# A change to a kernel

A Trainium2 kernel in Tile. Each change is traced through the code before it is run; then its result is given, and at the end why.

## The reference

~~~python
import jax, jax.numpy as jnp
from jax import lax
import numpy as np
D_MODEL = 1024
BATCH = 1
SEQ = 2048
DEPTH = 1
CHUNK = 64
POOL_WIDTH = D_MODEL // 2
POOL_GROUPS = 4
POOL_GROUP_DIM = POOL_WIDTH // POOL_GROUPS
POOL_WINDOWS = (2, 4, 8, 16)
CONV_WIDTH = D_MODEL // 2
CONV_K = 31
D_FF = 4 * D_MODEL
IN_COLS = POOL_WIDTH + 2 * CONV_WIDTH + 2 * D_MODEL
EPS = 1e-6
kernel_name = "hybrid_pool_conformer_conv_gated_block"
def rmsnorm(x, g):
    xf = x.astype(jnp.float32)
    y = xf * lax.rsqrt(jnp.mean(xf * xf, axis=-1, keepdims=True) + EPS)
    return (y * g.astype(jnp.float32)).astype(x.dtype)
def layernorm(x, g, b):
    xf = x.astype(jnp.float32)
    mu = jnp.mean(xf, axis=-1, keepdims=True)
    var = jnp.mean(jnp.square(xf - mu), axis=-1, keepdims=True)
    y = (xf - mu) * lax.rsqrt(var + EPS)
    return (y * g.astype(jnp.float32) + b.astype(jnp.float32)).astype(x.dtype)
def trailing_mean_minus_self(u, window):
    uf = u.astype(jnp.float32)
    c = jnp.cumsum(uf, axis=1)
    c_prev = jnp.pad(c, ((0, 0), (window, 0), (0, 0)))[:, : u.shape[1], :]
    count = jnp.minimum(jnp.arange(1, u.shape[1] + 1, dtype=jnp.float32), float(window))
    mean = (c - c_prev) / count[None, :, None]
    return (mean - uf).astype(u.dtype)
def pool_mixer(u, pool_w, pool_scale, w_pool_out):
    groups = jnp.split(u, POOL_GROUPS, axis=-1)
    pooled = jnp.stack([trailing_mean_minus_self(g, w) for g, w in zip(groups, POOL_WINDOWS)], axis=2)
    mixed = jnp.einsum('bsgc,gcd->bsgd', pooled, pool_w)
    mixed = mixed.reshape(u.shape) * pool_scale
    return mixed @ w_pool_out
def conformer_conv(glu_in, conv_w, conv_b, ln_g, ln_b, w_conv_out):
    a, gate = jnp.split(glu_in, 2, axis=-1)
    v = a * jax.nn.sigmoid(gate)
    rhs = conv_w.astype(v.dtype)[:, None, :]
    v = lax.conv_general_dilated(v, rhs, window_strides=(1,), padding=[(CONV_K - 1, 0)],
                                 dimension_numbers=('NWC', 'WIO', 'NWC'),
                                 feature_group_count=CONV_WIDTH) + conv_b
    v = layernorm(v, ln_g, ln_b)
    v = jax.nn.silu(v)
    return v @ w_conv_out
def setup_inputs(seed: int = 0) -> dict:
    key = jax.random.key(seed)
    ks = jax.random.split(key, 20)
    L, D = DEPTH, D_MODEL
    nrm = lambda k, shape, fan_in: jax.random.normal(k, shape, jnp.float32) * (fan_in ** -0.5)
    gain = lambda k, shape: 1.0 + 0.05 * jax.random.normal(k, shape, jnp.float32)
    return {
        "x": jax.random.normal(ks[0], (BATCH, SEQ, D), jnp.float32),
        "norm_mix_pre": gain(ks[1], (L, D)),
        "w_in": nrm(ks[2], (L, D, IN_COLS), D),
        "pool_w": nrm(ks[3], (L, POOL_GROUPS, POOL_GROUP_DIM, POOL_GROUP_DIM), POOL_GROUP_DIM),
        "pool_scale": gain(ks[4], (L, POOL_WIDTH)),
        "w_pool_out": nrm(ks[5], (L, POOL_WIDTH, D), POOL_WIDTH),
        "conv_w": nrm(ks[6], (L, CONV_K, CONV_WIDTH), CONV_K),
        "conv_b": 0.02 * jax.random.normal(ks[7], (L, CONV_WIDTH), jnp.float32),
        "conv_ln_g": gain(ks[8], (L, CONV_WIDTH)),
        "conv_ln_b": 0.02 * jax.random.normal(ks[9], (L, CONV_WIDTH), jnp.float32),
        "w_conv_out": nrm(ks[10], (L, CONV_WIDTH, D), CONV_WIDTH),
        "w_o": nrm(ks[11], (L, D, D), D),
        "norm_mix_post": gain(ks[12], (L, D)),
        "norm_mlp_pre": gain(ks[13], (L, D)),
        "w_up": nrm(ks[14], (L, D, D_FF), D),
        "w_down": nrm(ks[15], (L, D_FF, D), D_FF),
        "norm_mlp_post": gain(ks[16], (L, D)),
    }
def reference(x, norm_mix_pre, w_in, pool_w, pool_scale, w_pool_out, conv_w, conv_b,
              conv_ln_g, conv_ln_b, w_conv_out, w_o, norm_mix_post, norm_mlp_pre,
              w_up, w_down, norm_mlp_post):
    for l in range(DEPTH):
        h = rmsnorm(x, norm_mix_pre[l])
        proj = h @ w_in[l]
        u_pool, u_glu, g_a, g_b = jnp.split(
            proj, [POOL_WIDTH, POOL_WIDTH + 2 * CONV_WIDTH, POOL_WIDTH + 2 * CONV_WIDTH + D_MODEL], axis=-1)
        branch_a = pool_mixer(u_pool, pool_w[l], pool_scale[l], w_pool_out[l])
        branch_b = conformer_conv(u_glu, conv_w[l], conv_b[l], conv_ln_g[l], conv_ln_b[l], w_conv_out[l])
        merged = jax.nn.sigmoid(g_a) * branch_a + jax.nn.sigmoid(g_b) * branch_b
        x = x + rmsnorm(merged @ w_o[l], norm_mix_post[l])
        h = rmsnorm(x, norm_mlp_pre[l])
        f = jnp.square(jax.nn.relu(h @ w_up[l])) @ w_down[l]
        x = x + rmsnorm(f, norm_mlp_post[l])
    return x
_drawn_inputs = setup_inputs
def setup_inputs(seed=0):
    import zlib
    import numpy as np
    out = dict(_drawn_inputs(seed))
    spreads = {}
    factors = {'conv_b': 3.583, 'conv_ln_b': 6.818}
    for name, (base, spread) in spreads.items():
        noise = np.random.default_rng([zlib.crc32(name.encode()), seed]).standard_normal(out[name].shape)
        drawn = base * np.exp(spread * noise) if base else spread * noise
        out[name] = __import__('jax').numpy.asarray(drawn.astype(out[name].dtype))
    for name, factor in factors.items():
        out[name] = (out[name] * factor).astype(out[name].dtype)
    return out
~~~

## The kernel

This version passes the check below. Parts that the changes do not touch are left out, as marked.

~~~python
from contextlib import ExitStack, contextmanager, nullcontext
import concourse.bass as bass
import concourse.tile as tile
from concourse import mybir
from concourse._compat import with_exitstack
from concourse.masks import make_identity
F32 = mybir.dt.float32
F32R = mybir.dt.float32r
I32 = mybir.dt.int32
AF = mybir.ActivationFunctionType
ALU = mybir.AluOpType
NOSYNC = mybir.DependencyInfo(mybir.DependencyClass.NoSync, mybir.DependencyReason.SCHED_ONLY)
P = 128
D = 1024
SEQ = 2048
T = 512
TB = 1024
NB = SEQ // TB
DC = D // P
CPS = DC // 2
CW = 512
CC = CW // P
TAPS = 31
DFF = 4096
SLABS = DFF // D
WINDOWS = (2, 4, 8, 16)
HALO = 16
EPS = 1e-6
AHEAD = 260
URGENT = 1500
SQ = 2.0**-24
MAGIC = float(0x5F3759DF)
C_PRE = 0
C_PSC = 8
C_CB = 12
C_LG = 16
C_LB = 20
C_POST = 24
C_MPRE = 32
C_MPOST = 40
C_CNT = 48
C_CW = C_CNT + 4 * HALO
NCONST = C_CW + CC * TAPS
GLU, POOL, GA, GB = (((4, 2), (5, 3)), ((0, 1),), ((6, 8), (7, 9)), ((10, 12), (11, 13)))
# ... lines 45 to 50 stand in the diff
    return ap.bitcast(F32)
@with_exitstack
def block_kernel(
    ctx: ExitStack,
    tc: tile.TileContext,
    xt: bass.AP,
    w_in: bass.AP,
    w_pool: bass.AP,
    w_po: bass.AP,
    w_co: bass.AP,
    w_o: bass.AP,
    w_up: bass.AP,
    w_down: bass.AP,
    params: bass.AP,
    out: bass.AP,
):
    nc = tc.nc
    def pool(name, bufs, stack=ctx, **kw):
        return stack.enter_context(tc.tile_pool(name=name, bufs=bufs, **kw))
    PS = dict(space=bass.MemoryType.PSUM)
    p_const = pool("const", 1)
    p_dram = pool("dram", 1, space=bass.MemoryType.DRAM)
    p_sm = pool("psm", 2)
    p_wr = pool("pwr", 4)
    p_ws = pool("pws", 2)
    p_wh = pool("pwh", 3)
    p_wl = pool("pwl", 3)
    ps_mm = pool("psmm", 3, **PS)
    ps_rb = pool("psrb", 2, **PS)
    seq = [0]
    def nm(s):
        seq[0] += 1
        return f"{s}_{seq[0]}"
    def mk(pl, tag, dt=F32, shape=(P, TB)):
        return pl.tile(list(shape), dt, tag=tag, name=nm(tag))
    def dram(tag, shape=(P, TB), dt=F32):
        return p_dram.tile(list(shape), dt, tag=nm(tag), name=nm(tag))
    def two(ap):
        return ap.rearrange("p (c t) -> p c t", c=2)
    def per_token(ap):
        return ap.unsqueeze(1).to_broadcast([P, 2, T])
    def add(o, a, b):
        return nc.vector.tensor_tensor(o, a, b, op=ALU.add)
    def sub(o, a, b):
        return nc.vector.tensor_tensor(o, a, b, op=ALU.subtract)
    def mul(o, a, b):
        return nc.vector.tensor_tensor(o, a, b, op=ALU.mult)
    def load(o, src):
        return nc.sync.dma_start(o, src)
    def aside(o, src):
        return nc.gpsimd.dma_start(o, src)
    def store(o, src):
        return nc.scalar.dma_start(o, src)
    marks = {}
    def mark(i):
        marks[i.ins.engine] = i.ins
        return i
    def ordered(i):
        to = marks.get(mybir.EngineType.PE)
        if to is not None:
            tc.add_manual_dep(i.ins, to.name, NOSYNC, reason="main line")
        return i
    class InOrder:
        def __init__(self, *engines):
            self.engines, self.last = engines, {}
            self.skip()
        def skip(self):
            self.at = len(nc.cur_bb.bb.instructions)
        def __call__(self):
            for i in nc.cur_bb.bb.instructions[self.at :]:
                if i.engine in self.engines:
                    if i.engine in self.last:
                        tc.add_manual_dep(i, self.last[i.engine].name, NOSYNC, reason="in order")
                    self.last[i.engine] = i
            self.skip()
    @contextmanager
    def behind():
# ... lines 128 to 130 left out
        start = next(k for k in reversed(range(len(traced))) if traced[k] is last) + 1
        for i in traced[start:]:
            to = at.get(i.engine, at.get(mybir.EngineType.PE))
            if to is not None:
# ... lines 135 to 168 left out
    def split_w(src, n=TB, low=None, home=None):
# ... lines 170 to 172 left out
        if low is None:
# ... lines 174 to 178 left out
    def load_w(src, key):
        with tc.high_priority(offset=ahead[0]):
# ... lines 181 to 183 left out
            w = split_w(raw) if known is None else None
            if key is None:
                return w
        if w is None:
            with tc.high_priority(offset=260):
                w = split_w(raw, low=known)
        if known is None:
# ... lines 191 to 194 left out
    def flush():
# ... lines 196 to 198 left out
        later.clear()
# ... lines 200 to 203 left out
    def matmuls(ps, w, at, rhs, start=True, stop=True, main=True):
        order = passes(len(rhs))
        for n, (wp, k, xp) in enumerate(order):
# ... lines 207 to 229 left out
    def spans(ps):
        if isinstance(ps, tuple):
            return [(slice(q * T, (q + 1) * T), p) for q, p in enumerate(ps)]
        return [(slice(0, TB), ps)]
    def weight_parts(src, key, b, keep, raw):
# ... lines 235 to 265 left out
        def part(i):
            with tc.high_priority(offset=ahead[0]):
# ... lines 268 to 272 left out
            with tc.high_priority(offset=40):
                t = source(i)
                w = raw.pop(("w", i), None)
                if w is None and not ((key, i, "low") in kept and b):
                    w = split_w(t)
            if w is None:
                with tc.high_priority(offset=80):
# ... lines 280 to 286 left out
    def token_parts(ops, raw, pl, tag, tmp, order=(1, 2, 5, 6, 3, 7, 4)):
# ... lines 288 to 331 left out
    class Octet:
# ... lines 333 to 345 left out
        def run(self, i, then, bg):
            w, cells = self.w.pop(i, None) or self.weight(i), self.parts.need(i)
            if then is not None:
                self.parts.need(then)
            acc = {1: "x", 2: "z", 6: "x", 5: "y", 7: "x", 3: "y", 4: "x"}[i]
            if i in (1, 2, 5):
                self.ps[acc] = psum(self.lab)
            ps = self.ps[acc]
            product(ps, w, cells, start=i in (1, 2, 5), stop=i in (2, 3, 4))
            flush()
            if i == 1:
                self.s1 = self.held(ps)
                if self.s2 is not None:
                    self.sink(0, 0, self.s2, self.s1)
            elif i == 2 and self.s1 is None:
                self.s2 = self.held(ps)
            elif i == 2:
                self.sink(0, 0, ps, self.s1)
            elif i == 6:
                self.s6 = self.held(ps)
            elif i == 5:
                self.s5 = self.held(ps)
            elif i == 7:
                self.sink(1, 1, ps, self.s5)
            elif i == 3:
                self.sink(0, 1, ps, self.s6)
            else:
                self.sink(1, 0, ps, None)
            bg()
    LOOK, NORM = (4, 4, 4, 2, 2, 2, 2, 2, 2), (0, 1)
    class Plain:
        def __init__(self, src, key, parts, sink, lab):
            self.src, self.key, self.parts, self.sink, self.lab = src, key, parts, sink, lab
            self.raw, self.w, self.block = {}, {}, {}
        def get(self, q):
            self.raw[q] = mk(p_wr, "wr")
            load(self.raw[q], self.src[q])
        def part(self, job):
            t, k = job[1:]
            return (8, 3)[k] if t else ("u", k)
        def weight(self, m, t, k):
            q = 2 * m + k
            low = kept.get((self.key, (1, 2, "21", 4)[q], "low")) if t else None
            with tc.high_priority(offset=URGENT if not t else ahead[0]):
                if q not in self.raw:
                    self.get(q)
                w = split_w(self.raw.pop(q), low=low)
            if not t:
                kept[self.key, (1, 2, "21", 4)[q], "low"] = o = dram("kept")
                aside(o, f32(w[1]))
            return w
        def prepare(self, *job):
            self.w[job] = self.weight(*job)
        def run(self, job, then, bg):
            m, t, k = job
            w = self.w.pop(job, None) or self.weight(*job)
            cells = self.parts.need(self.part(job))
            if then is not None:
                self.parts.need(then)
            if k == 0:
                self.ps = psum(self.lab)
            product(self.ps, w, cells, start=k == 0, stop=k == 1)
            flush()
            bg()
            if k and t:
                self.sink(m, t, self.ps, None)
            elif k:
                self.block[m] = tr()
                mark(nc.scalar.copy(self.block[m], self.ps))
        def norm(self, m):
            o = self.block[m]
            mul(two(o), two(o), per_token(r0[0]))
            self.sink(m, 0, o, None)
    def run_first(o, p, bg, dve):
        jobs = [(o, (m, 1, k)) for m in (0, 1) for k in (0, 1)]
        jobs += [(p, i) for i in (5, 6, 3, 7, 4)]
        for n, (u, i) in enumerate(jobs[:-1]):
            v, j = jobs[min(n + LOOK[n], len(jobs) - 1)]
            u.run(i, v.part(j) if v is o else j, bg)
            if n in NORM:
# ... lines 426 to 440 stand in the diff
    def root_acc(st, ss, inv_n, at=0, start=None, stop=True):
        for g in range(G):
            nc.tensor.matmul(
                st[:, at + g : at + g + 1], ss[:, g * P : (g + 1) * P], inv_n,
                start=start is None or (start and g == 0), stop=stop, skip_group_check=True,
            )
    def root_psum():
        return mk(ps_rb, "rb", F32, (P, T))
    def idle(n, tile, to=None):
        for k in range(n):
            i = nc.tensor.matmul(
                tile.rearrange("p (g q) -> p g q", g=G),
                ones, ones.unsqueeze(1).to_broadcast([P, G, P]), start=True, stop=True,
            ).ins
            if to is not None and k == 0:
                tc.add_manual_dep(i, to.name, NOSYNC, reason="in order")
        return tile
    def root_pe(*ss, inv_n):
        st = root_psum()
        for t, s in enumerate(ss):
            root_acc(st, s, inv_n, t * G)
        return st[:, : len(ss) * G]
    def root_dve(st, q=None):
        n = st.shape[1]
        def sm(tag, dt=F32):
            return small(tag, n, dt)
        a = sm("sa")
        if q is None:
            nc.vector.tensor_scalar(a, st, EPS, None, op0=ALU.add)
        else:
            t = sm("s1")
            mul(t, st, q)
            t2 = sm("s2")
            mul(t2, t, q)
            nc.vector.tensor_scalar(a, t2, SQ**-2, EPS, op0=ALU.mult, op1=ALU.add)
        y = sm("sy", I32)
        nc.vector.tensor_scalar(y, a.bitcast(I32), -0.5, MAGIC, op0=ALU.mult, op1=ALU.add)
        y = f32(y)
        def step(op, x, c, z, tag, o=ALU.mult):
            r = sm(tag)
            nc.vector.scalar_tensor_tensor(r, x, c, z, op0=op, op1=o)
            return r
        h = sm("s1")
        mul(h, y, y)
        h2 = sm("s2")
        mul(h2, h, a)
        h = step(ALU.add, h2, -10.0 / 3.0, h2, "s1")
        y = step(ALU.add, h, 5.0, y, "sy")
        h = sm("s1")
        mul(h, y, y)
        h = step(ALU.mult, h, -0.5 * 0.375**3, a, "s2")
        y = step(ALU.add, h, 1.5 * 0.375, y, "sy")
        if q is not None:
            y2 = sm("sy")
            mul(y2, y, q)
            y = y2
        return y
    def root_short(a, scale):
        n = a.shape[1]
        def sm(tag, dt=F32):
            return small(tag, n, dt)
        def step(op, x, c, z, tag, o=ALU.mult):
            r = sm(tag)
            nc.vector.scalar_tensor_tensor(r, x, c, z, op0=op, op1=o)
            return r
        y = sm("sy", I32)
        nc.vector.tensor_scalar(y, a.bitcast(I32), -0.5, MAGIC, op0=ALU.mult, op1=ALU.add)
        y = f32(y)
        h = sm("s1")
        mul(h, y, y)
        h2 = sm("s2")
        mul(h2, h, a)
        h = step(ALU.add, h2, -10.0 / 3.0, h2, "s1")
        y = step(ALU.add, h, 5.0, y, "sy")
        h = sm("s1")
# ... lines 516 to 518 left out
    def spread_dve(y, tmp):
# ... lines 520 to 523 left out
        if tmp is None:
            return yh, yl
        dg = mk(*tmp, F32R)
        for i, part in enumerate((yh, yl)):
# ... lines 528 to 542 left out
    def spread_pe(dg, w=None, order=False):
# ... lines 544 to 554 left out
        for i in (0, 1):
            nc.tensor.matmul(
                rb, ones if w is None else w, dg[:, i * T : (i + 1) * T],
# ... lines 558 to 560 left out
    def spread_now(st, tmp):
        with tc.high_priority(offset=URGENT):
            return spread_pe(spread_dve(root_dve(st), tmp))
    def spread_steps(y, tmp, lag, got):
        halves = range(y.shape[1] // G)
        dgs = [spread_dve(y[:, t * G : (t + 1) * G], tmp) for t in halves]
        yield lag
        for t in halves:
# ... lines 569 to 573 left out
    class Squares:
        def __init__(self, tmp):
            self.tmp, self.ss = tmp, None
        def add(self, src, scale=1.0, own=False):
            sq = src if own else mk(*self.tmp)
            nc.scalar.activation(sq, src, AF.Square, scale=scale)
            if self.ss is None:
# ... lines 581 to 624 left out
    def first_half(o):
        with tc.high_priority(offset=URGENT):
# ... lines 627 to 665 left out
    def first_parts(ops, cells):
        for k in (0, 1):
            ops["u", k] = []
            for j in (0, 1):
                c = 2 * k + j
                hi, lo = mk(*BIG, F32R), mk(*BIG, F32R)
                with tc.high_priority(offset=URGENT):
# ... lines 673 to 707 left out
    def block_out(a, b):
        if b is None:
# ... lines 710 to 713 left out
    def glu(b, parts):
        def one(u):
            sg = {}
            def sink(m, t, ps, s):
                g = block_out(ps, s)
                if m == 0:
                    sg[t] = g if s is not None else tr()
# ... lines 721 to 733 left out
    def pool_in(b, parts):
        def sink(m, t, ps, s):
            o = block_out(ps, s)
            if o is ps:
# ... lines 738 to 743 left out
    def gate(b, parts, at, to, lab, keep):
        def one(u):
            def sink(m, t, ps, s):
                g = block_out(ps, s)
                o = tr() if g is ps else g
# ... lines 749 to 753 left out
    def conv_steps(b, groups, ahead=True):
# ... lines 755 to 759 left out
        for c in groups:
            if v is None:
# ... lines 762 to 786 left out
    def norm_steps(b, lag):
# ... lines 788 to 818 left out
        halves = [ss[:, t * T : (t + 1) * T] for t in (0, 1)]
        def got(t, rb):
            nc.scalar.copy(r[:, t * T : (t + 1) * T], rb)
        yield from inv_rms_steps(halves, inv_c, TR, lag, got)
# ... lines 823 to 843 left out
        raw = mk(p_wr, "wr")[:, :CW]
# ... lines 845 to 896 left out
    def fetch(d, b):
        with tc.high_priority(offset=60):
# ... lines 899 to 906 left out
    def ahead_by_one(keys, fetch_one, n=1):
        coming = []
        for i, k in enumerate(keys):
# ... lines 910 to 912 left out
    def branch_a(b, mixed, bg):
        def gate_of(k):
            sg = tr()
            with tc.high_priority(offset=150) if b else nullcontext():
# ... lines 917 to 919 left out
        for (c, t), sg in ahead_by_one(keys, gate_of, 2):
# ... lines 921 to 927 left out
            with tc.high_priority(offset=URGENT):
                mark(mul(sg, ps, sg))
            load(mad[b, c, t], sg)
            bg()
    def merge(b, bg, made=none):
        z = fetch(zd, b)
        merged = {}
        def gate_of(k):
            sg, ma = tr(), tr()
            with tc.high_priority(offset=100) if b else nullcontext():
                load(sg, sbd[(b, *k)])
                load(ma, mad[(b, *k)])
            return sg, ma
        keys = [(c, t) for c in range(CPS) for t in (0, 1)]
        for (c, t), (sg, ma) in ahead_by_one(keys, gate_of, 1 + b):
            if t == 0:
                w = load_w(w_co[c], ("co", c))
            ps = psum("B")
            for q in (0, 1):
                i = matmuls(ps[:, q * T : (q + 1) * T], w, CC * q, half(z, t))
            mark(i)
            flush()
            mark(mul(sg, ps, sg))
            if b:
                merged[c, t] = mk(*BIG)
                add(merged[c, t], sg, ma)
                made(merged, {(1, 1): 2, (2, 0): 1, (2, 1): 1, (3, 0): 1}.get((c, t), 0))
            else:
                add(sg, sg, ma)
                merged[c, t] = split(sg, *BIG)
            bg()
        return merged
    q2, floors = {}, {}
    def out_proj(b, merged, halves, bg, made, early=none):
        o, x, rbs = {}, {}, {}
        chain = None
        def make(c, t):
            mul(two(o[c, t]), two(o[c, t]), per_token(rbs[t]))
            add(x[c, t], x[c, t], o[c, t])
            aside(x1d[b, c, t], x[c, t])
            gained(o[c, t], x[c, t], C_MPRE, c)
            return o[c, t]
        raw = lazily(make)
        for ts in halves:
            sq = {t: Squares(TR) for t in ts}
            for c in range(CPS):
                ws = [load_w(w_o[c % 2, 2 * (c // 2) + i], ("wo", c, i)) for i in (0, 1)]
                for t in ts:
                    ps = psum("wo")
                    for i in (0, 1):
                        for k in (0, 1):
                            i_mm = matmuls(
                                ps[:, i * T : (i + 1) * T], ws[k], 4 * i,
                                cell_rhs([merged[2 * k + j, t] for j in (0, 1)]),
                                start=k == 0, stop=k == 1,
                            )
                    mark(i_mm)
                    flush()
                    o[c, t] = mk(*BIG)
                    sq[t].add(ps)
                    gained(o[c, t], ps, C_POST, c)
                    bg()
                    if (c, t) == (1, 1):
                        early()
                    if chain is not None:
                        with behind():
                            if next(chain, 0) == 0 and c >= 2:
                                made(raw, 2)
            for t in ts:
                for c in range(CPS):
                    x[c, t] = mk(*BIG)
                    aside(x[c, t], xt[b, c, t])
            def roots(ts=ts, sq=sq):
                def got(k, rb):
# ... lines 1002 to 1007 stand in the diff
                    next(g)
                yield 1
                drain(g)
            chain = roots()
        return chain
    WO = tuple((o, i) for i in ((1, 2),) for o in (0, 1) for i in (1, 2))
    WO += tuple((o, i) for i in (6, 7, 4, 5, 3) for o in (0, 1))
    def merged_parts(ops, cells):
        raw = lambda c, t: cells[c, t]
        t1, t2 = {}, {}
        def minus(a, b, home=TR):
            o = mk(*home)
            sub(o, a, b)
            return o
        def part(i, j, x):
            ops.setdefault(i, []).append(split(x, *BIG))
        J = (0, 1)
        for j in J:
            part(1, j, raw(j, 0))
            yield
        for j in J:
            t1[j] = minus(raw(j, 1), raw(j, 0), BIG)
        yield
        for j in J:
            part(2, j, raw(2 + j, 0))
            yield
        for j in J:
            t2[j] = minus(raw(2 + j, 1), t1[j], BIG)
            part(6, j, t2[j])
            yield
        for j in J:
            part(7, j, minus(raw(2 + j, 1), raw(j, 1)))
            yield
        for j in J:
            part(4, j, minus(raw(2 + j, 0), t2[j]))
            yield
        for j in J:
            part(5, j, t1[j])
            yield
        for j in J:
            part(3, j, raw(2 + j, 1))
            yield
    def out_weights(u):
        src, s = w_o[u], {}
        def get(q):
            t = mk(p_wr, "wr")
            load(t, src[q])
            return t
        def source(i):
            if i == 6:
                s[1], s[2] = fo(), fo()
                add(s[1], get(2), get(3))
                sub(s[2], s[1], get(0))
                return s[2]
            if i == 5:
                return s[1]
            if i == 3:
                sub(s[2], get(1), s[2])
                return s[2]
            if i == 7:
                t = mk(p_ws, "ws")
                sub(t, get(0), get(2))
                return t
            return get({1: 0, 2: 1, 4: 3}[i])
        low = {1: (u, 0), 2: (u, 1), 4: (u + 2, 1)}
        def part(i):
            with tc.high_priority(offset=AHEAD):
                known = kept[("wo", *low[i]), "low"] if i in low else None
                return split_w(source(i), low=known)
        return part
    def out_proj_2(b, cells, made):
        o, x, rbs = {}, {}, {}
        sq = {t: Squares(TR) for t in (0, 1)}
        weight = [out_weights(u) for u in (0, 1)]
# ... lines 1082 to 1088 left out
        raw = lazily(make)
# ... lines 1090 to 1092 left out
        def sink(c, t, p, s):
            o[c, t] = mk(*BIG)
            if s is not None:
                with tc.high_priority(offset=300):
# ... lines 1097 to 1104 left out
        def roots(t):
            def got(_, rb):
                rbs[t] = rb
            with tc.high_priority(offset=URGENT):
# ... lines 1109 to 1115 left out
        for n, (u, i) in enumerate(WO):
# ... lines 1117 to 1148 left out
    def mlp_scale(b, buf):
        st = None
        for t in (0, 1):
            sq = Squares(buf)
            for c in range(0, CPS, 2):
                x = [mk(*buf) for _ in (0, 1)]
                for i in (0, 1):
                    load(x[i], x1d[b, c + i, t])
                yield 2
                sq.add(x[0], own=True)
                sq.add(x[1], own=True)
            yield 1
            ss = sq.total()
            yield 3
            if st is None:
                st = root_psum()
            root_acc(st, ss, inv_d, t * G)
        yield 1
        if b:
            f = floors[b] = p_const.tile([P, G], F32, tag="floor", name="floor")
            nc.vector.tensor_scalar(
                f, st[:, :G], EPS, EPS**0.5 * SQ, op0=ALU.add, op1=ALU.mult
            )
            mul(f, f, f)
        r = root_dve(st[:, : 2 * G])
        q = p_const.tile([P, 2 * G], F32, tag=f"q{b}", name=f"q{b}")
        mul(q, r, r)
        for t in (0, 1):
            q2[b, t] = q[:, t * G : (t + 1) * G]
        yield
    def mlp_up(b, parts):
        def one(u):
            f, other = {}, {}
            late = (b and u >= 2) or u >= 4
            def fetch_other():
                h = u - SLABS
                for k, at in (
                    (("T3", (1, h, (0, 0))), ("T2", (1, h, "T1")), ("T4", (0, u, (0, 0))))
                    if u >= SLABS else (("T1", (0, u, (0, 0))),)
                ):
                    other[k] = fo()
                    load(other[k], fd[at])
            def sink(m, t, ps, s):
                o = tr()
                if s is not None:
                    mark(add(o, ps, s))
                    ps = o
                mark(nc.scalar.activation(o, ps, AF.Relu))
                nc.scalar.activation(o, o, AF.Square)
                f[m, t] = o
                def keep(i, cell, how=load):
                    fd[b, u, i] = dram("fd")
                    how(fd[b, u, i], cell)
                if (m, t) != (0, 1) or not late:
                    keep((m, t), o, store)
                if b and (m, t) == (0, 0):
                    for k, d in other.items():
                        if k == "T4":
                            sub(d, d, other["T2"])
                        else:
                            sub(d, o, d)
                        keep(k, d, aside)
                if len(f) == 3 and (1, 0) not in f:
                    d = tr()
                    sub(d, f[1, 1], f[0, 1])
                    keep("t3", d)
                    if late:
                        sub(f[0, 1], f[0, 1], f[0, 0])
                        keep("t1", f[0, 1])
                    if late:
                        e = f["e"] = tr()
                        add(e, d, f[0, 0])
                        keep("t2", e)
                if late and (m, t) == (1, 0):
                    h = tr()
# ... lines 1224 to 1230 stand in the diff
            yield from g
    class Lane:
        def __init__(self, rate, *gens):
            self.rate, self.gens, self.credit, self.wait = rate, list(gens), 0, 0
        def __call__(self):
            if self.wait:
                self.wait -= 1
                return
            self.credit += self.rate
            while self.credit >= 1 and self.gens:
                self.credit -= 1
                n = next(self.gens[0], 0)
                if n == 0:
                    self.gens.pop(0)
                    self.credit += 1
                elif n:
                    self.wait, self.credit = n - 1, 0
        def empty(self):
            with behind():
                for g in self.gens:
                    drain(g)
            self.gens = []
    lanes = []
    def bg():
        with behind():
            for lane in lanes:
                lane()
    def drain(gen):
        for _ in gen:
            pass
    def empty():
        for lane in lanes:
            lane.empty()
        lanes.clear()
    def run(*octets, **left):
        run_octets([o for group in octets for o in group], bg, **left)
    ahead[0] = 45
    cells0 = lazily(first_cell)
    parts = Parts(lambda ops: first_parts(ops, cells0))
    o1, o2 = glu(0, parts)
    first_half(o1)
    r = mk(p_ss, "r", F32, (P, W))[:, :TB]
    n0, n1 = (FirstNorm(t, r) for t in (0, 1))
    dve = InOrder(mybir.EngineType.DVE)
    def opening():
        act = InOrder(mybir.EngineType.Activation)
        idle(20, root_psum())
        with tc.high_priority(offset=URGENT):
            parts.step()
            o1.prepare(0, 0, 0)
            parts.need(("u", 0))
            parts.need(("u", 1))
            o1.prepare(0, 0, 1)
            n0.squares()
            o1.prepare(1, 0, 0)
            n1.squares()
        dve()
        o1.run((0, 0, 0), None, none)
        o1.run((0, 0, 1), None, none)
        with tc.high_priority(offset=URGENT):
            n0.sums()
            n0.root()
            o1.prepare(1, 0, 1)
            act()
            o2.prepare(1)
        dve()
        o1.run((1, 0, 0), None, none)
        with tc.high_priority(offset=URGENT):
            n0.spread()
            n1.sums()
            cells0(0, 0), cells0(1, 0)
            parts.need(1)
            n1.root()
        r0[0] = n0.r
        dve()
        o1.run((1, 0, 1), None, none)
        with tc.high_priority(offset=URGENT):
# ... lines 1308 to 1311 left out
        o2.run(1, None, none)
        with tc.high_priority(offset=URGENT):
# ... lines 1314 to 1317 left out
        o2.run(2, None, none)
        dve.skip()
        with tc.high_priority(offset=URGENT):
# ... lines 1321 to 1327 left out
    def then(f, o, at=4):
        was = o.run
        def run(i, *a):
            was(i, *a)
            if i == at:
                f()
        o.run = run
        return o
# ... lines 1336 to 1343 left out
    run_first(o1, then(lambda: lanes.append(stats), then(after_glu, o2, 6)), bg, dve)
    run(
        [then(more, pi)],
        gate(0, parts, 3, sad, "ga", "lows"),
        gate(0, parts, 5, sbd, "gb", "sums"),
        left=o2,
# ... lines 1350 to 1354 left out
    lanes.clear()
# ... lines 1356 to 1373 left out
    run(
        [then(pooling, then(parting, pi, 5))],
# ... lines 1376 to 1383 left out
    merged = merge(0, bg)
# ... lines 1385 to 1387 left out
    chain = out_proj(
        0, merged, ((0,), (1,)), bg, parts.some, lambda: fetched.extend(fetch_spread(mxd, 1))
    )
    lanes.clear()
# ... lines 1392 to 1438 left out
    octs = mlp_up(0, parts)
    then(faster, octs[1])
    run(octs)
# ... lines 1442 to 1447 left out
    SHARED, ALONE = (5, 6, 3, 7), (4,)
# ... lines 1449 to 1453 left out
    def weight_down(i, s, o, home=None):
# ... lines 1455 to 1465 left out
        with tc.high_priority(offset=AHEAD):
# ... lines 1467 to 1475 left out
    def token_cells(s, i, b, home=TR, hi_home=BIG):
# ... lines 1477 to 1486 left out
        with tc.high_priority(offset=AHEAD):
            cells = []
            for j in (0, 1):
# ... lines 1490 to 1493 left out
                if m is not None:
# ... lines 1495 to 1510 left out
    def down_product(s, i, b, w, cells):
        first = s == 0 or (s, i, b) == (1, *FILL[1:])
        for o in (0, 1):
# ... lines 1514 to 1520 left out
            bg()
# ... lines 1522 to 1547 left out
    class Finish:
# ... lines 1549 to 1559 left out
        def steps(self, lag, sooner=0):
            sq = Squares(FO)
            for c in self.order:
                while c not in self.ready:
                    yield 1
                with tc.high_priority(offset=sooner):
                    self.squares(sq, c)
                yield
            with tc.high_priority(offset=sooner):
# ... lines 1569 to 1595 left out
    def at_end(f, w, cells):
# ... lines 1597 to 1628 left out
        def sums(h, parts, st, start, stop):
            for n, part in enumerate(parts):
# ... lines 1631 to 1654 left out
        with tc.high_priority(offset=URGENT):
# ... lines 1656 to 1687 left out
            for k, n in enumerate(f.order[2:]):
# ... lines 1689 to 1697 left out
            for i, queue in enumerate((store, load)):
# ... lines 1699 to 1703 left out
    jobs = [(s, i, b) for i in SHARED for s in range(SLABS) for b in range(NB)]
    jobs += [(s, i, b) for b in range(NB) for i in ALONE for s in range(SLABS)]
    END = jobs[-SLABS:]
    FILL = (0, SHARED[-1], 0)
    jobs.remove(FILL)
# ... lines 1709 to 1711 left out
    def filler():
        s, i, b = FILL
        cells = fill.pop("cells")
        for o in (0, 1):
# ... lines 1716 to 1722 left out
            bg()
    LEVEL = ORDER
    def level_weight(part, p, n):
        with tc.high_priority(offset=AHEAD):
            t = mk(p_wr, "wr")
            o = {1: 2 * n, 2: 2 * (n + 2), 4: 2 * (n + 2) + 1}.get(p)
            load(t, level[part, p, n] if o is None else w_down[o, part - 1])
# ... lines 1730 to 1738 left out
    def level_loads(part, p, homes, units=range(SLABS)):
        with tc.high_priority(offset=AHEAD):
# ... lines 1741 to 1759 left out
            there = {}
            for k in NEED:
                if u + 1 < SLABS:
                    there[k] = get(u + 1, k)
                if k == 22:
                    t = mk(*(BIG if u % 2 else FO))
                    sub(t, here[22], here[12])
                    kept_as("V3", u + SLABS, t)
                elif k == 12:
                    sub(here[12], here[12], here[11])
                    kept_as("V1", u, here[12])
                elif k == 11:
                    sub(here[22], here[22], here[12])
                    kept_as("V2", u + SLABS, here[22])
                else:
                    sub(here[21], here[21], here[22])
                    kept_as("V4", u + SLABS, here[21])
                yield
            here = there
    def level_parts(los, sooner=AHEAD):
        with tc.high_priority(offset=sooner):
            return [parted(mk(*BIG, F32R), lo) for lo in los]
    sums_of, taken_of = {}, {}
    def level_product(p, w, cells):
        a = {1: "x", 2: "z", 6: "x", 7: "x", 4: "x", 5: "y", 3: "y"}[p]
        if p in (1, 2, 5):
            sums_of[a] = psum("down")
        ps = sums_of[a]
        for n in (0, 1):
            product(
                ps, w[n], cells[2 * n : 2 * n + 2],
                start=p in (1, 2, 5) and n == 0, stop=p in (2, 4, 3) and n == 1,
            )
            if n == 0:
                bg()
        with tc.high_priority(offset=AHEAD):
            if p in (1, 5, 6, 4):
                o = taken_of[p] = mk(*BIG)
                mark(nc.scalar.copy(o, ps))
                if p == 4:
                    c00[1, 0] = o
            else:
                of, k = {2: (1, (0, 0)), 7: (5, (1, 1)), 3: (6, (0, 1))}[p]
                c00[k] = taken_of[of]
                mark(add(c00[k], ps, c00[k]))
        bg()
    def level_half(p, n, w, cells):
        a = {1: "x", 2: "z", 6: "x", 7: "x", 4: "x", 5: "y", 3: "y"}[p]
        if p in (1, 2, 5) and n == 0:
            sums_of[a] = psum("down")
        ps = sums_of[a]
        product(
            ps, w, cells, start=p in (1, 2, 5) and n == 0, stop=p in (2, 4, 3) and n == 1
        )
        if n:
            k = {1: (0, 0), 2: (0, 0), 6: (0, 1), 3: (0, 1), 5: (1, 1), 7: (1, 1), 4: (1, 0)}[p]
            with tc.high_priority(offset=AHEAD):
                mark(add(c00[k], c00[k], ps))
            if p in (2, 3, 7, 4):
                fin[k[1], 0].ready[k[0]] = c00[k]
        bg()
    cells = {}
    merged = Parts(lambda ops: merged_parts(ops, cells))
    def made(whole, n):
        cells.update(whole)
        for _ in range(n):
            merged.step()
    cells.update(merge(1, none, made))
    parts = Parts(lambda ops: token_parts(ops, lambda c, t: parts.raw(c, t), *BIG, TR))
    chain = out_proj_2(1, merged, parts.some)
    lanes += [Lane(1, chain)]
    filler()
    octs = mlp_up(1, parts)
    then(lambda: lanes.extend([Lane(1, chain_of(level_weights(1, 0, fo), level_weights(1, 1, fo), scales()))]), octs[1], 1)
    got = []
# ... lines 1835 to 1841 stand in the diff
    here, coming = coming[0], coming[1:]
    for n, p in enumerate(LEVEL):
        with behind():
            if n + 1 < len(LEVEL):
                following = [level_weight(1, LEVEL[n + 1], k) for k in (0, 1)]
                there = level_parts(coming.pop(0))
            else:
                following = [weight_down(jobs[0][1], jobs[0][0], o) for o in (0, 1)]
            if n + 2 < len(LEVEL):
                coming.append(level_loads(1, LEVEL[n + 2], (BIG, TR, BIG, TR, BIG)[n]))
            else:
                coming.append(token_cells(*jobs[n + 2 - len(LEVEL)], BIG))
        level_product(p, w, here)
        w, here = following, there
    HALVES = [(p, n) for p in LEVEL for n in (0, 1)]
    at = next(n for n, job in enumerate(jobs) if job[1] in ALONE)
    PREPARE = (0, 3, 0)
    items = jobs[:at] + HALVES + jobs[at:]
    loads, split_of, weights = {}, {}, {}
    def loads_at(n):
        if n < len(items) and n not in loads:
            loads[n] = True
            if len(items[n]) == 3:
                split_of[n] = token_cells(*items[n], BIG if n < 4 else TR)
            else:
                p, h = items[n]
                loads[n] = level_loads(2, p, BIG if n % 4 < 2 else TR, range(2 * h, 2 * h + 2))
    def parts_at(n):
        if n < len(items) and len(items[n]) == 2 and n not in split_of:
            split_of[n] = level_parts(loads[n])
    for n in range(len(coming)):
        loads[n], split_of[n] = True, coming[n]
    for n, item in enumerate(items[:-SLABS]):
        if len(item) == 2:
            p, h = item
            if n == at:
                lanes += [Lane(2, fin[0, 1].steps(2), fin[1, 1].steps(2))]
            w = weights.pop(n)
            here = split_of.pop(n)
            with behind():
                for k in (n + 1, n + 2):
                    if k not in weights and k < at + len(HALVES):
                        weights[k] = level_weight(2, *items[k])
                for k in range(n + 1, n + 5):
                    if k < at + len(HALVES) + 1:
                        loads_at(k)
                for k in (n + 1, n + 2):
                    parts_at(k)
            level_half(p, h, w, here)
            continue
        s, i, b = item
        if item == (1, 3, 0):
            for o in (0, 1):
                t = fo()
                load(t, fill[o, 0])
                add(u[o, 0], u[o, 0], t)
        if item == PREPARE:
            lanes.append(Lane(1.2, chain_of(level_weights(2, 1, fo), level_cells())))
        if (s, i, b) == (0, ALONE[0], 0):
            lanes.append(Lane(3, fin[0, 0].steps(2, 150)))
        if n and (i in ALONE or b == 0 or (s, i) == FILL[:2]):
            w = [weight_down(i, s, o) for o in (0, 1)]
        here = split_of.pop(n)
        with behind() if n < 8 else nullcontext():
            for k in (n + 1, n + 2):
                loads_at(k)
            if at - 2 <= n < at:
                loads_at(n + 3)
            if n + 1 == at:
                parts_at(at)
                parts_at(at + 1)
                weights[at] = level_weight(2, *items[at])
        down_product(s, i, b, w, here)
    coming = [split_of[n] for n in range(len(items) - SLABS, len(items)) if n in split_of]
    end = []
    lanes.append(Lane(2, fin[1, 0].first_squares()))
    for n, (s, i, b) in enumerate(END):
# ... lines 1919 to 1927 left out
        bg()
    empty()
    at_end(fin[1, 0], w, end)
def kernel(**inputs):
# ... lines 1932 to 1942 left out
    def octets(w, which):
# ... lines 1944 to 1968 left out
    arrays = {
        "xt": g["x"].reshape(NB, 2, T, CPS, 2, P).transpose(0, 3, 1, 5, 4, 2).reshape(NB, CPS, 2, P, TB),
        "w_in": octets(g["w_in"], IN_OCTS),
# ... lines 1972 to 1974 left out
        "w_o": octets(g["w_o"], ((0, 2), (1, 3))),
        "w_up": octets(g["w_up"], up_octs),
        "w_down": np.concatenate([octets(w, ((0, 2), (1, 3))) for w in g["w_down"].reshape(4, D, D)]),
# ... lines 1978 to 1988 left out
~~~

## The check

Each version is built for the chip and then run in the instruction-level simulator with its race detector on. The run must end, and the outputs must be finite and agree with the reference within bounds. A version can fail by a data race, a semaphore race, a deadlock, NaN or inf, wrong values, a read of memory that it has not written, or a refusal by the build. The simulator fills memory that was never written with NaN and refuses most reads of bytes that still belong to an earlier tile. Tile gives a tile its slot at its first write; tiles of one tag take their slots in the order in which the code first writes them, while other ready work may be reordered; a deadlock over slots is found when the kernel is built.

## Change 1, to the kernel above

~~~diff
--- before.py
+++ after.py
@@ -45,6 +45,7 @@
 IN_OCTS = GLU + POOL + GA + GB
 START = ((0, 1), (0, 2), (1, 2), (1, 1), (0, 5), (0, 6), (0, 3), (0, 7))
 START += ((1, 6), (0, 4), (1, 5), (1, 7), (1, 3), (1, 4))
+START_2 = ((0, 1), (1, 1), (0, 2), (1, 2)) + START[4:]
 ORDER = (1, 2, 6, 5, 7, 3, 4)
 IDLE = (7, 5)
 def f32(ap):
@@ -426,15 +427,17 @@
                 dve.skip()
                 o.norm(NORM.index(n))
                 dve()
-    def run_octets(octets, bg, left=None):
-        jobs = [(octets[k], i) for k, i in START]
-        jobs += [(o, i) for o in octets[2:] for i in ORDER]
-        if left is not None:
-            jobs.insert(1, (left, 4))
+    def run_octets(octets, bg, left=None, start=START):
+        jobs = [(octets[k], i) for k, i in start]
+        jobs += [(o, i) for k, o in enumerate(octets) for i in ORDER if (k, i) not in start]
+        clear = {
+            max(jobs.index((octets[k], i)) for i in (1, 2) if (k, i) in start): octets[k]
+            for k in (1, 2) if (k, 2) in start
+        }
         for n, (o, i) in enumerate(jobs):
             o.run(i, jobs[min(n + (2 if n > 3 else 1), len(jobs) - 1)][1], bg)
-            if (o, i) == (octets[1], 1):
-                o.raw.clear()
+            if n in clear:
+                clear[n].raw.clear()
     G = T // P
     def small(tag, n, dt=F32):
         return mk(p_sm, tag, dt, (P, 2 * G))[:, :n]
@@ -1002,6 +1005,9 @@
                     rbs[ts[k]] = rb
                 with tc.high_priority(offset=URGENT):
                     ss = [sq[t].total() for t in ts]
+                if ts == halves[-1]:
+                    yield 1
+                with tc.high_priority(offset=URGENT):
                     st = root_pe(*ss, inv_n=inv_d)
                     y = root_dve(st)
                     g = spread_steps(y, None, 1, got)
@@ -1224,7 +1230,7 @@
                     sub(h, o, f["e"])
                     keep("t4", h)
             o = Octet(w_up, u, b, parts, sink, "up", "sums" if u < 2 else None)
-            return then(fetch_other, o, 2 if u == 1 else 1) if b else o
+            return then(fetch_other, o, 1) if b else o
         return [one(u) for u in range(2 * SLABS)]
     def chain_of(*gens):
         for g in gens:
@@ -1835,7 +1841,7 @@
     then(lambda: got.append(level_loads(1, LEVEL[0], BIG)), octs[-1], 5)
     then(lambda: got.append(level_loads(1, LEVEL[1], BIG)), octs[-1], 3)
     then(lambda: got.append(level_parts(got.pop(0), 40)), octs[-1], 7)
-    run(octs)
+    run(octs, start=START_2)
     empty()
     coming = got
     w = [level_weight(1, LEVEL[0], k) for k in (0, 1)]
~~~

### Trace

1. The hunks in order.
 - Hunk 1 adds `START_2`, a 14-job order that puts (1, 1) before (0, 2) and (1, 2).
 - Hunk 2 rewrites `run_octets`: a `start` argument, a filtered tail of jobs, a `clear` dictionary, and the loss of `jobs.insert(1, (left, 4))`. It touches the job list, `o.raw` and the PSUM accumulators of the octets.
 - Hunk 3 adds a `yield 1` in `roots` of `out_proj` for the last half, between the totals and `root_pe`.
 - Hunk 4 runs `fetch_other` after job 1 for octet u = 1 in place of job 2; it touches the `fo()` tiles and `fd` reads.
 - Hunk 5 passes `start=START_2` to the last `run(octs)`.

2. `START_2` coverage. `START[4:]` is (0,5), (0,6), (0,3), (0,7), (1,6), (0,4), (1,5), (1,7), (1,3), (1,4). With the four leading pairs, octet 0 has 1, 2, 5, 6, 3, 7, 4 and octet 1 has 1, 2, 6, 5, 7, 3, 4. All seven products occur once for each. The tail `if (k, i) not in start` adds nothing for k = 0, 1 and all seven of `ORDER` for k ≥ 2, the same set as `octets[2:]`. The list closes.

3. Does the order (1,1) before (1,2) break `Octet.run`? At i = 1, `self.s1 = self.held(ps)` is taken and `self.s2` should be None, so no sink runs. At i = 2 with `s1` set, `self.sink(0, 0, ps, self.s1)` runs. Octet 0 has always gone this way. The cell sink sees (0, 0) once, before 7, 3 and 4. This closes on the branch `elif i == 2`.

4. PSUM under `START_2`. `ps_mm` has 3 buffers of [128, 1024] fp32, two banks each. The first writes are 0x, 1x, 0z, 1z, 0y. 0x and 1x stay open until their job 4. 0z is released after its sink, then 1z takes that slot, then 0y. At most three are live, with 1y first written at (1,5), after (0,3) and (0,4) have ended octet 0's y and x. No accumulator needs a fourth slot.

5. The `clear` dictionary. For k = 1 under `START`, (1,2) is at index 2 and (1,1) at 3, so the maximum is 3, the same moment as the old test `(o, i) == (octets[1], 1)`. Under `START_2`, the indices are 1 and 3, so it is again 3. (2, 2) is in neither list, so k = 2 is skipped. In the call with `left=o2`, the old list would have had one more job at index 1; the new list and its indices agree with each other. This part closes.

6. The removed insertion. Who else runs job 4 of the octet handed in as `left`? `run_first` builds `jobs += [(p, i) for i in (5, 6, 3, 7, 4)]` and loops over `enumerate(jobs[:-1])`. There are 4 + 5 = 9 jobs, and indices 0 to 7 run. Index 7 is (p, 7). The job (p, 4) at index 8 is only a look-ahead target. The opening runs `o2.run(1, None, none)` and `o2.run(2, None, none)`. So the seven products of `o2` are 1, 2, 5, 6, 3, 7 and then, only through `left`, 4.

7. The call is `run([then(more, pi)], gate(0, parts, 3, ...), gate(0, parts, 5, ...), left=o2,` and `run` forwards `**left` to `run_octets`. The new body accepts `left=None` and names it nowhere. Its jobs come from `octets`, which holds `pi` and the gates, not `o2`. No printed line afterwards runs `o2`. Product 4 of `o2` therefore has no remaining issuer among the printed lines.

8. What is lost with it? In `Octet.run`, the i = 4 branch is `self.sink(1, 0, ps, None)`, the only place where output block (1, 0) is delivered. In `glu`, the m = 0 sinks make `sg[t]`; the m = 1 sink's lines, 721 to 733, are left out. By the reference, `v = a * sigmoid(gate)`, the m = 1 blocks are the gated values. For `o2`, (1, 1) is delivered at product 7, while (1, 0), token half 0 of the second pair of conv channel chunks of block 0, is never delivered.

9. A second loss follows. `run_first(o1, then(lambda: lanes.append(stats), then(after_glu, o2, 6)), bg, dve)` wraps `o2.run` with the default `at=4`. The hook appends `stats` only after job 4 of `o2`. As that job is gone, `stats` never enters `lanes` by this line. Whether lines 1350 to 1354 drain it otherwise is not printed.

10. Could a reader avoid the missing half? `conv_steps(0, groups)` must convolve all four channel chunks over both halves of block 0, since `merge(0, bg)` fetches `zd` and uses `half(z, t)` for t = 0 and 1. Nothing else writes these bytes: `o1` covers the other pair of GLU entries. The depthwise convolution with 31 taps reads half 0 of the two chunks directly, and the halo of half 1 as well. The layernorm sums over all 512 channels, so it also mixes them. If `stats` carries that chain and is never run, `zd` itself is unwritten. In both cases a read meets bytes without a writer.

11. In what form does it show? Intermediate DRAM tiles such as `x1d[b, c, t]` and `mad[b, c, t]` are written by plain DMA into existing entries, so those dictionaries are filled beforehand; this suggests the same for the gated values and `zd`. Then the load finds an existing tile with no earlier write. The simulator fills such memory with NaN, and the check counts a read of unwritten memory. A missing dictionary key would stop the build instead; the storing lines are left out, so this remains second.

12. The unfinished PSUM group of `o2` is no separate fault. On hardware `stop` is only the last-matmul flag, and the Trainium skill's PSUM page says that flag has no observable effect there; these matmuls also pass `skip_group_check=True`. The x tile's last accessor becomes product 7's readers, so its slot is released and the later first matmul uses start.

13. The `yield 1` in `roots`. `ss` is formed before the yield and read by `root_pe` after it. For halves ((0,), (1,)), only ts = (1,) gets it. The chain is a generator whose caller steps or drains it; one further step delays `rbs[1]`. `make` for t = 1 needs `rbs[1]`, and the remaining drain lines, 1392 onwards, are left out. No printed line shows it read early.

14. `fetch_other` for u = 1 after job 1. It reads `fd[0, 1, "T1"]` after one product instead of two. `other` is consumed at sink (0, 0), which under `START_2` runs at (1, 2), after (1, 1), so the fetch still precedes its use. Under the old hook at 2, (0, 0) would run first within that call and leave `other` empty, so this edit is needed by the new order.

15. Ranking. The dropped `left` job is certain on every schedule and occurs in block 0. The other hunks hold. The forecast is failure, most likely reported as a read of never-written conv input or conv output, with a build error or NaN as the alternatives.

Verdict before the run: it reads memory that it has not written, or goes out of bounds (chance of passing: 3 in 100).

### Result

The version produced NaN or inf.

~~~text
NonfiniteError: vd_6_91 has 65536 nan elements, 48.57685009487666%
~~~

## Trying a fix

Steps 6 to 8 found it: without `jobs.insert(1, (left, 4))`, product 4 of `o2` never runs. Likely the read covers 128 × (1024 + 30) elements of `vd_6_91`: 65536 = 128 × 512 is one unwritten token half, 48.58% of 134912. The insertion must return before `clear` takes its indices.

~~~diff
--- before.py
+++ after.py
@@ -431,4 +431,6 @@
         jobs = [(octets[k], i) for k, i in start]
         jobs += [(o, i) for k, o in enumerate(octets) for i in ORDER if (k, i) not in start]
+        if left is not None:
+            jobs.insert(1, (left, 4))
         clear = {
             max(jobs.index((octets[k], i)) for i in (1, 2) if (k, i) in start): octets[k]
~~~

Job 4 of `o2` again delivers block (1, 0) and fires the `stats` hook. `clear` then finds (1, 1) at index 4 in that call, the old moment; calls without `left` are unchanged. The patch opens no new accumulator order. The first fault hid everything later in the simulation, so `START_2`, the earlier `fetch_other` and the extra `yield 1` were built but are untested there, which is the remaining risk. Chance of passing: 88 in 100.

The patched version passed the check.

The run confirms that the restored job cures the fault. It tested the patched version as a whole, so `START_2`, the hook at 1 and the `yield 1` are not proven singly, and it was not run on a chip. The patch takes back only the removal of the insertion and keeps the rest of the change. That the read of `vd_6_91` covers 1024 + 30 columns stays a reading of left-out lines.

## Why change 1 failed

Each octet needs all seven products, and each product needs one issuer; the rule comes from `Octet.run`, where each output block is delivered in the branch of a product: (0, 0) at the later of 1 and 2, and (1, 0) only at 4. Before the change, these lines were protected by the insert in `run_octets`, which took over the job that `run_first` leaves out with `jobs[:-1]`. A chip would be harmed too (not run): the GLU values for that half are never computed, so later reads take whatever the memory held.

The trace in hindsight. The forecast was right in its cause. Steps 6 and 7 decided it, and step 8 named the lost sink.

Step 15 has a false part on the form of the report: "most likely reported as a read of never-written conv input or conv output". The run reported NaN, which the step listed only as an alternative.

The result settles step 11's doubt: a missing key did not stop the build. Its "an existing tile with no earlier write" goes too far: about 51% of what was read of `vd_6_91` is not NaN, so that part had been written. Steps 8 to 11 rested partly on left-out sink and convolution lines. Step 9's second loss, `stats`, is absent from the patched version, whose insert runs job 4 again. Step 13's remaining drain lines are left out, but the patched version keeps that `yield 1` and passed.

Step 14 misreads two details. For u = 1 `fetch_other` loads `fd[0, 1, (0, 0)]`, and "T1" is only its key in `other`. And "after one product instead of two" is false, since under `START` job 2 was the first product of octet 1. Its conclusion, that the new order needs this edit, stands.

To carry over. When a job-list builder is rewritten, check that every parameter it still accepts is used, and that a job which an earlier loop skips with `[:-1]` still has an issuer, along with any hook hung on that job.
